# A change to a kernel

A Trainium2 kernel in Tile. Each change is traced through the code before it is run; then its result is given, and at the end why.

## The reference

~~~python
import math
import jax, jax.numpy as jnp
from jax import lax
import numpy as np
D_MODEL = 2048
BATCH = 1
SEQ = 256
DEPTH = 1
MLA_HEADS = 8
QK_NOPE = 128
QK_ROPE = 64
V_HEAD = 128
Q_LORA = 512
KV_LORA = 512
ROPE_THETA = 10000.0
SWA_Q_HEADS = 16
SWA_KV_HEADS = 2
SWA_GROUP = SWA_Q_HEADS // SWA_KV_HEADS
SWA_HEAD_DIM = 64
WINDOW = 128
BLOCK = 128
REL_BUCKETS = 32
REL_MAX_DIST = 128
MLP_HIDDEN = 4 * D_MODEL
EPS = 1e-6
MLA_WIDTH = MLA_HEADS * V_HEAD
SWA_WIDTH = SWA_Q_HEADS * SWA_HEAD_DIM
MIX_WIDTH = MLA_WIDTH + SWA_WIDTH
SWA_KV_WIDTH = SWA_KV_HEADS * SWA_HEAD_DIM
IN_WIDTH = Q_LORA + KV_LORA + QK_ROPE + SWA_WIDTH + 2 * SWA_KV_WIDTH
IN_SPLIT_POINTS = (
    Q_LORA,
    Q_LORA + KV_LORA,
    Q_LORA + KV_LORA + QK_ROPE,
    Q_LORA + KV_LORA + QK_ROPE + SWA_WIDTH,
    Q_LORA + KV_LORA + QK_ROPE + SWA_WIDTH + SWA_KV_WIDTH,
)
kernel_name = "hymba_mla_swa_sink_t5_relu2"
def rms_norm(x, g):
    xf = x.astype(jnp.float32)
    xf = xf * lax.rsqrt(jnp.mean(xf * xf, axis=-1, keepdims=True) + EPS)
    return (xf * g.astype(jnp.float32)).astype(x.dtype)
def rope_angles(positions):
    inv = 1.0 / (ROPE_THETA ** (jnp.arange(0, QK_ROPE, 2, dtype=jnp.float32) / QK_ROPE))
    ang = positions.astype(jnp.float32)[..., None] * inv
    return jnp.cos(ang), jnp.sin(ang)
def apply_rope(x, cos, sin):
    xf = x.astype(jnp.float32)
    x1, x2 = xf[..., : QK_ROPE // 2], xf[..., QK_ROPE // 2:]
    out = jnp.concatenate([x1 * cos - x2 * sin, x2 * cos + x1 * sin], axis=-1)
    return out.astype(x.dtype)
def t5_bucket(dist):
    n = jnp.maximum(dist, 0)
    max_exact = REL_BUCKETS // 2
    n_safe = jnp.maximum(n, 1).astype(jnp.float32)
    large = max_exact + (jnp.log(n_safe / max_exact) / math.log(REL_MAX_DIST / max_exact)
                         * (REL_BUCKETS - max_exact)).astype(jnp.int32)
    large = jnp.minimum(large, REL_BUCKETS - 1)
    return jnp.where(n < max_exact, n, large)
def mla_attention(c_q, c_kv, k_rope_raw, cos, sin, q_a_norm, w_q_b, kv_a_norm, w_kv_b):
    B, S, _ = c_q.shape
    nb = S // BLOCK
    q = (rms_norm(c_q, q_a_norm) @ w_q_b).reshape(B, S, MLA_HEADS, QK_NOPE + QK_ROPE)
    q_nope = q[..., :QK_NOPE]
    q_rope = apply_rope(q[..., QK_NOPE:], cos[:, :, None, :], sin[:, :, None, :])
    k_rope = apply_rope(k_rope_raw, cos, sin)
    kv = (rms_norm(c_kv, kv_a_norm) @ w_kv_b).reshape(B, S, MLA_HEADS, QK_NOPE + V_HEAD)
    k_nope, v = kv[..., :QK_NOPE], kv[..., QK_NOPE:]
    qn_blocks = q_nope.reshape(B, nb, BLOCK, MLA_HEADS, QK_NOPE).transpose(1, 0, 2, 3, 4)
    qr_blocks = q_rope.reshape(B, nb, BLOCK, MLA_HEADS, QK_ROPE).transpose(1, 0, 2, 3, 4)
    key_idx = jnp.arange(S)
    scale = (QK_NOPE + QK_ROPE) ** -0.5
    def block_fn(args):
        qn, qr, blk = args
        s = (jnp.einsum('bqhd,bkhd->bhqk', qn, k_nope)
             + jnp.einsum('bqhr,bkr->bhqk', qr, k_rope)).astype(jnp.float32) * scale
        q_idx = blk * BLOCK + jnp.arange(BLOCK)
        causal = key_idx[None, :] <= q_idx[:, None]
        s = jnp.where(causal, s, -jnp.inf)
        p = jax.nn.softmax(s, axis=-1).astype(v.dtype)
        return jnp.einsum('bhqk,bkhd->bqhd', p, v)
    out = lax.map(block_fn, (qn_blocks, qr_blocks, jnp.arange(nb)))
    return out.transpose(1, 0, 2, 3, 4).reshape(B, S, MLA_WIDTH)
def _band(t):
    prev = jnp.concatenate([jnp.zeros_like(t[:, :1]), t[:, :-1]], axis=1)
    return jnp.concatenate([prev, t], axis=2)
def swa_sink_attention(q, k, v, positions, rel_bias, sinks):
    B, S, _ = q.shape
    nb = S // BLOCK
    q = q.reshape(B, nb, BLOCK, SWA_KV_HEADS, SWA_GROUP, SWA_HEAD_DIM)
    k_band = _band(k.reshape(B, nb, BLOCK, SWA_KV_HEADS, SWA_HEAD_DIM))
    v_band = _band(v.reshape(B, nb, BLOCK, SWA_KV_HEADS, SWA_HEAD_DIM))
    pos = positions.reshape(B, nb, BLOCK)
    pos_band = _band(pos)
    s = jnp.einsum('bnqhgd,bnkhd->bnhgqk', q, k_band).astype(jnp.float32) * (SWA_HEAD_DIM ** -0.5)
    bucket = t5_bucket(pos[:, :, :, None] - pos_band[:, :, None, :])
    bias = rel_bias.astype(jnp.float32)[bucket]
    bias = bias.reshape(B, nb, BLOCK, 2 * BLOCK, SWA_KV_HEADS, SWA_GROUP).transpose(0, 1, 4, 5, 2, 3)
    s = s + bias
    qi = jnp.arange(BLOCK)[:, None] + BLOCK
    kj = jnp.arange(2 * BLOCK)[None, :]
    d = qi - kj
    in_window = (d >= 0) & (d < WINDOW)
    key_global = jnp.arange(nb)[:, None, None] * BLOCK + kj[None] - BLOCK
    valid = in_window[None] & (key_global >= 0)
    s = jnp.where(valid[None, :, None, None], s, -jnp.inf)
    sink = sinks.astype(jnp.float32).reshape(SWA_KV_HEADS, SWA_GROUP)[None, None, :, :, None, None]
    m = jnp.maximum(jnp.max(s, axis=-1, keepdims=True), sink)
    e = jnp.exp(s - m)
    p = e / (jnp.sum(e, axis=-1, keepdims=True) + jnp.exp(sink - m))
    out = jnp.einsum('bnhgqk,bnkhd->bnqhgd', p.astype(v_band.dtype), v_band)
    return out.reshape(B, S, SWA_WIDTH)
def setup_inputs(seed: int = 0) -> dict:
    key = jax.random.key(seed)
    ks = jax.random.split(key, 16)
    f32 = jnp.float32
    def w(k, shape, fan_in):
        return jax.random.normal(k, shape, f32) * (fan_in ** -0.5)
    def gain(k, shape):
        return 1.0 + 0.05 * jax.random.normal(k, shape, f32)
    x = jax.random.normal(ks[0], (BATCH, SEQ, D_MODEL), f32)
    offset = jax.random.randint(ks[1], (BATCH, 1), 0, 1024, dtype=jnp.int32)
    positions = offset + jnp.arange(SEQ, dtype=jnp.int32)[None, :]
    return {
        "x": x,
        "positions": positions,
        "rel_bias": 0.5 * jax.random.normal(ks[2], (REL_BUCKETS, SWA_Q_HEADS), f32),
        "attn_norm": gain(ks[3], (DEPTH, D_MODEL)),
        "w_in": w(ks[4], (DEPTH, D_MODEL, IN_WIDTH), D_MODEL),
        "q_a_norm": gain(ks[5], (DEPTH, Q_LORA)),
        "w_q_b": w(ks[6], (DEPTH, Q_LORA, MLA_HEADS * (QK_NOPE + QK_ROPE)), Q_LORA),
        "kv_a_norm": gain(ks[7], (DEPTH, KV_LORA)),
        "w_kv_b": w(ks[8], (DEPTH, KV_LORA, MLA_HEADS * (QK_NOPE + V_HEAD)), KV_LORA),
        "sinks": 0.5 * jax.random.normal(ks[9], (DEPTH, SWA_Q_HEADS), f32),
        "w_out": w(ks[10], (DEPTH, MIX_WIDTH, D_MODEL), MIX_WIDTH),
        "mlp_norm": gain(ks[11], (DEPTH, D_MODEL)),
        "w_up": w(ks[12], (DEPTH, D_MODEL, MLP_HIDDEN), D_MODEL),
        "w_down": w(ks[13], (DEPTH, MLP_HIDDEN, D_MODEL), MLP_HIDDEN),
        "final_norm": gain(ks[14], (D_MODEL,)),
    }
def reference(x, positions, rel_bias, attn_norm, w_in, q_a_norm, w_q_b, kv_a_norm, w_kv_b,
              sinks, w_out, mlp_norm, w_up, w_down, final_norm):
    h = x
    cos, sin = rope_angles(positions)
    for l in range(DEPTH):
        a = rms_norm(h, attn_norm[l])
        proj = a @ w_in[l]
        c_q, c_kv, k_rope, q_s, k_s, v_s = jnp.split(proj, IN_SPLIT_POINTS, axis=-1)
        y_mla = mla_attention(c_q, c_kv, k_rope, cos, sin,
                              q_a_norm[l], w_q_b[l], kv_a_norm[l], w_kv_b[l])
        y_swa = swa_sink_attention(q_s, k_s, v_s, positions, rel_bias, sinks[l])
        h = h + jnp.concatenate([y_mla, y_swa], axis=-1) @ w_out[l]
        m = rms_norm(h, mlp_norm[l])
        h = h + jnp.square(jax.nn.relu(m @ w_up[l])) @ w_down[l]
    return rms_norm(h, final_norm)
_drawn_inputs = setup_inputs
def setup_inputs(seed=0):
    import zlib
    import numpy as np
    out = dict(_drawn_inputs(seed))
    spreads = {}
    factors = {'attn_norm': 3.331, 'q_a_norm': 8.0, 'kv_a_norm': 6.024, 'sinks': 25.35, 'mlp_norm': 3.975}
    for name, (base, spread) in spreads.items():
        noise = np.random.default_rng([zlib.crc32(name.encode()), seed]).standard_normal(out[name].shape)
        drawn = base * np.exp(spread * noise) if base else spread * noise
        out[name] = __import__('jax').numpy.asarray(drawn.astype(out[name].dtype))
    for name, factor in factors.items():
        out[name] = (out[name] * factor).astype(out[name].dtype)
    return out
~~~

## The kernel

This version passes the check below. Parts that the changes do not touch are left out, as marked.

~~~python
import math
from contextlib import ExitStack
import concourse.bass as bass
import concourse.tile as tile
from concourse import bass_utils, mybir
from concourse.masks import make_identity
from concourse._compat import with_exitstack
F32 = mybir.dt.float32
F32R = mybir.dt.float32r
U8 = mybir.dt.uint8
I32 = mybir.dt.int32
AF = mybir.ActivationFunctionType
ALU = mybir.AluOpType
P = 128
S = 256
D = 2048
KC = D // P
NH_MLA = 8
NH_SWA = 16
LORA = 512
LC = LORA // P
HID = 8192
NQ = 4
QC = HID // NQ // P
EPS = 1e-6
NEG = -1e30
MAGIC = 12582912.0
WH = 1024
def _split_two_pi(bits=6, n=6):
    parts = []
    rest = 2.0 * math.pi
    for _ in range(n - 1):
        e = math.floor(math.log2(abs(rest)))
        q = 2.0 ** (e - bits + 1)
        v = round(rest / q) * q
        parts.append(v)
        rest -= v
    parts.append(rest)
    return parts
# ... lines 40 to 58 left out
):
    nc = tc.nc
    cpool = ctx.enter_context(tc.tile_pool(name="const", bufs=1))
    wpool = ctx.enter_context(tc.tile_pool(name="wpool", bufs=4))
    big = ctx.enter_context(tc.tile_pool(name="big", bufs=1))
    work = ctx.enter_context(tc.tile_pool(name="work", bufs=2))
    psd = ctx.enter_context(tc.tile_pool(name="psd", bufs=4, space=bass.MemoryType.PSUM))
    pss = ctx.enter_context(tc.tile_pool(name="pss", bufs=2, space=bass.MemoryType.PSUM))
    pst = ctx.enter_context(tc.tile_pool(name="pst", bufs=2, space=bass.MemoryType.PSUM))
    def dense_ps(name):
        return psd.tile([P, 512], F32, tag="d", name=name)
    def score_ps(name):
        return pss.tile([P, 512], F32, tag="s", name=name)
    def misc_ps(name):
        return pst.tile([P, 512], F32, tag="t", name=name)
    h = big.tile([P, KC, S], F32, tag="h", name="h")
    xs = big.tile([P, KC, 2 * S], F32R, tag="A", name="xs")
    g_sb = cpool.tile([P, 136], F32, name="g_sb")
    c_sb = cpool.tile([P, 4], F32, name="c_sb")
    G_ATTN, G_Q, G_KV, G_MLP, G_FIN = 0, 16, 20, 24, 40
    warm = cpool.tile([P, 1], F32, name="warm")
# ... lines 80 to 82 left out
    def load_part(src, n, name):
        raw = wpool.tile([P, WH], F32, tag="raw", name=f"raw_{name}")
        hi = wpool.tile([P, WH], F32R, tag="whi", name=f"hi_{name}")
        lo = wpool.tile([P, WH], F32R, tag="wlo", name=f"lo_{name}")
        nc.sync.dma_start(raw[:, :n], src)
        nc.scalar.copy(hi[:, :n], raw[:, :n])
        nc.vector.tensor_tensor(lo[:, :n], raw[:, :n], hi.bitcast(F32)[:, :n], op=ALU.subtract)
        return hi, lo
    def load_block(src, name):
        return [load_part(src[:, i * WH:(i + 1) * WH], WH, f"{name}_{i}") for i in range(2)]
    def mm_chunk(ps, w, col, act, k, first, last):
        hi, lo = w[col // WH]
        col = col % WH
        nc.tensor.matmul(ps[:, 0:2 * S], lhsT=hi[:, col:col + P], rhs=act(k, 0, 2 * S),
                         start=first, stop=False)
        nc.tensor.matmul(ps[:, S:2 * S], lhsT=lo[:, col:col + P], rhs=act(k, 0, S),
                         start=False, stop=last)
    def mm_tile(name, w, off, act, ks):
        ps = dense_ps(name)
        n = len(ks)
        for i, k in enumerate(ks):
            mm_chunk(ps, w, off + i * P, act, k, i == 0, i == n - 1)
        return ps
    def view(t):
        return lambda k, a, b: t[:, k, a:b]
    def evac_sum(ps, name):
        t = work.tile([P, S], F32, tag="evt", name=f"t_{name}", bufs=3)
        nc.scalar.copy(t, ps[:, S:2 * S])
        return t
    def split_scaled(dst, src, gcol):
        nc.scalar.activation(dst[:, 0:S], src, AF.Copy, scale=gcol)
        nc.vector.scalar_tensor_tensor(dst[:, S:2 * S], src, gcol, dst.bitcast(F32)[:, 0:S],
                                       op0=ALU.mult, op1=ALU.subtract)
    def split(dst, src):
        nc.scalar.copy(dst[:, 0:S], src)
        nc.vector.tensor_tensor(dst[:, S:2 * S], src, dst.bitcast(F32)[:, 0:S], op=ALU.subtract)
    def tmp1(name):
        return work.tile([P, S], F32, tag="t1", name=name, bufs=5)
    def rot(shape, dt, name):
        return work.tile(shape, dt, tag="rot", name=name, bufs=4)
    ident = cpool.tile([P, P], F32, name="ident")
    make_identity(nc, ident)
    ones = cpool.tile([P, P], F32, name="ones")
    nc.gpsimd.memset(ones, 1.0)
    mask_own = cpool.tile([P, P], F32, name="mask_own")
    nc.gpsimd.affine_select(out=mask_own, in_=ones, pattern=[[-1, P]], compare_op=ALU.is_ge,
                            fill=0.0, base=0, channel_multiplier=1)
    mask_ownT = cpool.tile([P, P], F32, name="mask_ownT")
    nc.gpsimd.affine_select(out=mask_ownT, in_=ones, pattern=[[1, P]], compare_op=ALU.is_ge,
                            fill=0.0, base=0, channel_multiplier=-1)
    mask_prevT = cpool.tile([P, P], F32, name="mask_prevT")
    nc.gpsimd.affine_select(out=mask_prevT, in_=ones, pattern=[[-1, P]], compare_op=ALU.is_gt,
                            fill=0.0, base=0, channel_multiplier=1)
    causal = cpool.tile([P, 3 * P], F32, name="causal")
# ... lines 137 to 144 left out
    nsink = cpool.tile([P, NH_SWA], F32, name="nsink")
    pos_sb = work.tile([P, 2 + S], I32, tag="pos", name="pos_sb", bufs=1)
# ... lines 147 to 149 left out
    def square_sum(acc, src, first, name, eng=nc.gpsimd):
        if first:
            nc.scalar.activation(acc, src, AF.Square)
        else:
            sq = work.tile([P, S], F32, tag="sq", name=f"sq_{name}", bufs=2)
            nc.scalar.activation(sq, src, AF.Square)
            eng.tensor_tensor(acc, acc, sq, op=ALU.add)
    def new_acc(name):
        return work.tile([P, S], F32, tag="acc", name=f"acc_{name}", bufs=2)
    def token_sums(acc_row, name):
        ps = misc_ps(f"ts_{name}")
        for b in range(2):
            nc.tensor.matmul(ps[:, b:b + 1], lhsT=acc_row[:, b * P:(b + 1) * P],
                             rhs=ones[:, 0:1], start=True, stop=True)
        return ps
    def small(name, w=2):
        return work.tile([P, w], F32, tag=f"sm_{name}", name=name, bufs=1)
    def rsqrt_small(v, name):
        s = small(f"sq_{name}")
        nc.scalar.activation(s, v, AF.Sqrt)
        y = small(f"y_{name}")
        nc.vector.reciprocal(y, s)
        t = small(f"nt_{name}")
        nc.vector.tensor_tensor(t, y, y, op=ALU.mult)
        nc.vector.scalar_tensor_tensor(t, t, -0.5, v, op0=ALU.mult, op1=ALU.mult)
        nc.vector.scalar_tensor_tensor(y, t, 1.5, y, op0=ALU.add, op1=ALU.mult)
        return y
    def bcast_ps(v, name):
        ps = misc_ps(f"bc_{name}")
        for b in range(2):
            dg = work.tile([P, P], F32, tag="diag", name=f"dg_{name}_{b}", bufs=2)
            nc.vector.tensor_scalar(dg, ident, v[:, b:b + 1], None, op0=ALU.mult)
            nc.tensor.matmul(ps[:, b * P:(b + 1) * P], lhsT=ones, rhs=dg, start=True, stop=True)
        return ps
    def mean_eps(acc_row, n, name):
        ps = token_sums(acc_row, name)
        v = small(f"ms_{name}")
        nc.vector.tensor_scalar(v, ps[:, 0:2], 1.0 / n, EPS, op0=ALU.mult, op1=ALU.add)
        return v
    n_i = rot([P, 3, P], I32, "n_i")
    n_f = rot([P, 3, P], F32, "n_f")
# ... lines 191 to 208 left out
    stats = big.tile([P, 12, S], F32, tag="B", name="stats")
    accx = stats[:, 0:4, :]
    def x_squares(i):
        xi = h[:, 4 * i:4 * i + 4, :]
        if i == 0:
            nc.scalar.activation(accx, xi, AF.Square)
        else:
            sqx = stats[:, 4 + 4 * (i % 2):8 + 4 * (i % 2), :]
            nc.scalar.activation(sqx, xi, AF.Square)
            nc.gpsimd.tensor_tensor(accx, accx, sqx, op=ALU.add)
    GROUPS = ((0, 1), (1, 1)) + tuple((c, 2) for c in range(2, KC, 2))
# ... lines 220 to 234 left out
    rel_hi = cpool.tile([P, 64], F32R, name="rel_hi")
    rel_lo = cpool.tile([P, 64], F32R, name="rel_lo")
# ... lines 237 to 239 left out
    lanes = [work.tile([P, 4096], U8, tag="e4", name=f"lanes{i}", bufs=2) for i in range(2)]
# ... lines 241 to 248 left out
    rstd_x = cpool.tile([P, S], F32, name="rstd_x")
    nc.vector.tensor_copy(rstd_x, rx_ps[:, 0:S])
    rstd_x8 = cpool.tile([P, S], F32, name="rstd_x8")
    nc.vector.tensor_scalar(rstd_x8, rx_ps[:, 0:S], 0.125, None, op0=ALU.mult)
    bias = big.tile([P, 2, NH_SWA, P], F32, tag="C", name="bias")
    biasT = big.tile([64, 2, 16, P], F32, tag="B", name="biasT")
# ... lines 255 to 268 left out
    def bias_load():
        for i in range(2):
            for qh in range(2):
                nc.gpsimd.dma_start(bias[qh * 64:(qh + 1) * 64, i, :, :],
                                    scratch2[2 * i + qh].rearrange("h q c -> q h c"))
            if i == 0:
                nc.gpsimd.affine_select(out=bias[:, 0, :, :], in_=bias[:, 0, :, :],
                                        pattern=[[0, NH_SWA], [-1, P]], compare_op=ALU.is_ge,
                                        fill=NEG, base=0, channel_multiplier=1)
    def sum_evac(dst, ps, name):
        t = evac_sum(ps, name)
        nc.vector.tensor_tensor(dst, ps[:, 0:S], t, op=ALU.add)
    def scaled_evac(dst, ps, rstd, name):
        t = evac_sum(ps, name)
        nc.vector.tensor_tensor(t, ps[:, 0:S], t, op=ALU.add)
        nc.vector.tensor_tensor(dst, t, rstd, op=ALU.mult)
    q_sb = {}
    lo_h, hi_h = slice(0, 64), slice(64, 128)
    kk = cpool.tile([P, 2, 2, S], F32R, name="kk")
    kt = tmp1("kt")
    vT = tmp1("vT")
    for t in range(2):
        q_sb[t] = work.tile([P, S], F32, tag="q_s", name=f"q_s{t}", bufs=8)
    first = ((kt, rstd_x), (vT, rstd_x), (q_sb[0], rstd_x8), (q_sb[1], rstd_x8))
    for j, (dst, rs) in enumerate(first):
        scaled_evac(dst, ps0[j], rs, f"in0_{j}")
    for kv, src in ((0, lo_h), (1, hi_h)):
# ... lines 296 to 298 left out
        for dst in (src, other):
            nc.vector.tensor_tensor(kk[dst, kv, 1, :], kt[src, :], kk.bitcast(F32)[src, kv, 0, :],
                                    op=ALU.subtract)
    v_sc = cpool.tile([P, 2, 2, 2, P], F32, name="v_sc")
# ... lines 303 to 309 left out
    def q_tile(t, ps):
        q = work.tile([P, S], F32, tag="q_s", name=f"q_s{t}", bufs=8)
        scaled_evac(q, ps, rstd_x8, f"q{t}")
        q_sb[t] = q
    y_s = {}
    pair_state = {}
    def swa_scores(t):
        kv = t // 4
        qv = q_sb[t]
        qs = work.tile([P, 2, S], F32R, tag="qs", name=f"qs{t}", bufs=2)
        for j, src in ((0, lo_h), (1, hi_h)):
            nc.scalar.copy(qs[src, j, :], qv[src, :])
        for j, src, dst in ((0, lo_h, hi_h), (1, hi_h, lo_h)):
# ... lines 323 to 333 left out
        st = rot([P, 2, 2, P], F32, f"st{t}")
# ... lines 335 to 343 left out
        nm = work.tile([P, 4], F32, tag="nm", name=f"nm{t}", bufs=2)
        nc.vector.tensor_reduce(nm, st.rearrange("p j i c -> p (j i) c"), op=ALU.max,
                                axis=mybir.AxisListType.X, negate=True)
        ns = nsink[:, hs].unsqueeze(2).broadcast_to([P, 2, 2])
        nm3 = nm.rearrange("p (j i) -> p j i", j=2)
        nc.vector.tensor_tensor(nm3, nm3, ns, op=ALU.min)
        es = work.tile([P, 4], F32, tag="es", name=f"es{t}", bufs=2)
        es3 = es.rearrange("p (j i) -> p j i", j=2)
        nc.vector.tensor_tensor(es3, nm3, ns, op=ALU.subtract)
        nc.scalar.activation(es, es, AF.Exp)
        l = work.tile([P, 4], F32, tag="l", name=f"l{t}", bufs=2)
        for j in range(2):
            for i in range(2):
                k = 2 * j + i
                nc.scalar.activation(st[:, j, i, :], st[:, j, i, :], AF.Exp,
                                     bias=nm[:, k:k + 1], accum_out=l[:, k:k + 1])
        nc.vector.tensor_tensor(l, l, es, op=ALU.add)
        nc.vector.reciprocal(l, l)
        for k in range(4):
            nc.vector.tensor_scalar(st[:, k // 2, k % 2, :], st[:, k // 2, k % 2, :],
                                    l[:, k:k + 1], None, op0=ALU.mult)
        pair_state[t] = st
    def swa_pv(t):
        st = pair_state.pop(t)
        tp = misc_ps(f"tp{t}")
        for k in range(4):
            nc.tensor.transpose(tp[:, k * P:(k + 1) * P], st[:, k // 2, k % 2, :], ident)
        tpv = tp.rearrange("p (j i c) -> p j i c", j=2, i=2)
        pt = rot([P, 2, 3, P], F32, f"pt{t}")
        nc.scalar.copy(pt[:, :, 0, :], tpv[:, :, 0, :])
        for w, m in ((1, mask_prevT), (2, mask_ownT)):
            nc.vector.tensor_tensor(pt[:, :, w, :], tpv[:, :, 1, :],
                                    m.unsqueeze(1).broadcast_to([P, 2, P]), op=ALU.mult)
        yp = misc_ps(f"yp{t}")
        for j in range(2):
            nc.tensor.matmul(yp[:, 0:S], lhsT=v_sc[:, 0, t // 4, j, :],
                             rhs=pt[:, j, 0:2, :].rearrange("p i c -> p (i c)"),
                             start=(j == 0), stop=False)
        for j in range(2):
            nc.tensor.matmul(yp[:, P:S], lhsT=v_sc[:, 1, t // 4, j, :], rhs=pt[:, j, 2, :],
                             start=False, stop=(j == 1))
        y_evac(NH_MLA + t, yp)
    ys = {}
    def y_evac(k, yp):
        half = 1 if k >= NH_MLA else 0
        if half not in ys:
            ys[half] = big.tile([P, 8, 2 * S], F32R, tag="B" if half else "C", name=f"ys{half}")
        split(ys[half][:, k % 8, :], yp[:, 0:S])
    acc_c = {}
    craw = {}
    def c_tile(which, i, ps):
        if i == 0:
            acc_c[which] = new_acc(which)
        scaled_evac(craw[which][:, i, :], ps, rstd_x, f"{which}{i}")
        square_sum(acc_c[which], craw[which][:, i, :], i == 0, f"{which}{i}")
    def c_norm(which, gbase, scale, dst):
        v = mean_eps(acc_c[which], LORA, which)
        y = rsqrt_small(v, which)
        if scale != 1.0:
            nc.vector.tensor_scalar(y, y, scale, None, op0=ALU.mult)
        ps = bcast_ps(y, which)
        for i in range(LC):
            cn = tmp1(f"cn_{which}{i}")
            nc.vector.scalar_tensor_tensor(cn, craw[which][:, i, :],
                                           g_sb[:, gbase + i:gbase + i + 1], ps[:, 0:S],
                                           op0=ALU.mult, op1=ALU.mult)
            split(dst[:, i, :], cn)
    sin_t = cpool.tile([P, S], F32, name="sin_t")
    cos_t = cpool.tile([P, S], F32, name="cos_t")
    def rope_tables():
# ... lines 414 to 420 left out
        for c in parts:
            nc.vector.scalar_tensor_tensor(ang, kf, -c, ang, op0=ALU.mult, op1=ALU.add)
        LIM = 3.1415925
        nc.vector.tensor_scalar(ang, ang, LIM, -LIM, op0=ALU.min, op1=ALU.max)
        nc.scalar.activation(sin_t, ang, AF.Sin)
        nc.scalar.activation(cos_t, ang, AF.Sin, scale=0.5)
        nc.vector.tensor_tensor(cos_t, cos_t, cos_t, op=ALU.mult)
        nc.vector.tensor_scalar(cos_t, cos_t, -2.0, 1.0, op0=ALU.mult, op1=ALU.add)
        nc.vector.tensor_scalar(sin_t, sin_t, c_sb[:, 2:3], None, op0=ALU.mult)
    def rope(dst, src, name):
        t = tmp1(f"rt_{name}")
        for o in range(0, P, 32):
            nc.scalar.copy(t[o:o + 32, :], src[o ^ 32:(o ^ 32) + 32, :])
        nc.vector.tensor_tensor(t, t, sin_t, op=ALU.mult)
        nc.gpsimd.tensor_tensor(dst, src, cos_t, op=ALU.mult)
        nc.gpsimd.tensor_tensor(dst, dst, t, op=ALU.add)
    krT = cpool.tile([P, 2, S], F32, name="krT")
    nc.gpsimd.memset(krT, 0.0)
    swa_sched = {}
    for t in range(8):
        swa_sched.setdefault(10 + t, []).append((swa_scores, t))
        swa_sched.setdefault(13 + t, []).append((swa_pv, t))
    craw["kv"] = work.tile([P, LC, S], F32, tag="e4", name="c_kv", bufs=2)
    ckvn = work.tile([P, LC, 2 * S], F32R, tag="ckvn", name="ckvn", bufs=1)
    for i in range(15):
        if i < 4:
            bias_block(i)
        if i == 3:
            bias_load()
        if i == 6:
            rope_tables()
        w = load_block(w_in[i], f"in{i}")
        ps = mm_tile(f"in{i}", w, 0, xsv, list(range(KC)))
        if i < 6:
            q_tile(2 + i, ps)
        elif i < 10:
            c_tile("kv", i - 6, ps)
        elif i < 14:
            if i == 10:
                craw["q"] = work.tile([P, LC, S], F32, tag="e4", name="c_q", bufs=2)
            c_tile("q", i - 10, ps)
        else:
            kr = tmp1("kr")
            scaled_evac(kr, ps, rstd_x, "kr")
            krr = tmp1("krr")
            rope(krr, kr, "kr")
            nc.vector.tensor_copy(krT[0:64, 0, :], krr[0:64, :])
            nc.vector.tensor_copy(krT[64:128, 1, :], krr[64:128, :])
        for f, a in swa_sched.get(i + 4, []):
            f(a)
        if i == 11:
            c_norm("kv", G_KV, 1.0, ckvn)
        if i == 14:
            cqn = big.tile([P, LC, 2 * S], F32R, tag="C", name="cqn")
            c_norm("q", G_Q, (128 + 64) ** -0.5, cqn)
    def swa_flush(idx):
        for f, a in swa_sched.get(idx, []):
            f(a)
    mla = big.tile([P, 28, S], F32, tag="A", name="mla")
    KN, QN, QR, VV = 0, 8, 16, 20
    kvv = view(ckvn)
    cqv = view(cqn)
    for b in range(2):
        w = load_block(w_kn[b], f"kn{b}")
        for j in range(4):
            ps = mm_tile(f"kn{b}_{j}", w, j * 512, kvv, list(range(LC)))
# ... lines 487 to 489 left out
    for b in range(2):
        w = load_block(w_v[b], f"v{b}")
        for tb in range(2):
            ps = dense_ps(f"v{b}_{tb}")
            for k in range(LC):
                hi, lo = w[k // 2]
                cs = slice((k % 2) * 512, (k % 2) * 512 + 512)
                th = ckvn[:, k, tb * P:(tb + 1) * P]
                tl = ckvn[:, k, S + tb * P:S + (tb + 1) * P]
                nc.tensor.matmul(ps, lhsT=th, rhs=hi[:, cs], start=(k == 0), stop=False)
                nc.tensor.matmul(ps, lhsT=th, rhs=lo[:, cs], start=False, stop=False)
                nc.tensor.matmul(ps, lhsT=tl, rhs=hi[:, cs], start=False, stop=(k == LC - 1))
            if tb == 1:
                swa_flush(21 + b)
            nc.scalar.copy(mla[:, VV + 4 * tb + 2 * b:VV + 4 * tb + 2 * b + 2, :],
                           ps.rearrange("p (a c) -> p a c", a=2))
    mstate = {}
    def mla_scores(hd):
        sp = score_ps(f"ms{hd}")
        for sl, nk in ((0, P), (1, S)):
            o = sp[:, 0:P] if sl == 0 else sp[:, P:3 * P]
            qs = slice(sl * P, (sl + 1) * P)
            nc.tensor.matmul(o, lhsT=mla[:, QN + hd, qs], rhs=mla[:, KN + hd, 0:nk],
                             start=True, stop=False)
            nc.tensor.matmul(o, lhsT=mla[:, QR + hd // 2, qs], rhs=krT[:, hd % 2, 0:nk],
                             start=False, stop=True)
        st = rot([P, 3 * P], F32, f"mst{hd}")
        nc.vector.tensor_tensor(st, sp[:, 0:3 * P], causal, op=ALU.add)
        nm = work.tile([P, 2], F32, tag="mnm", name=f"mnm{hd}", bufs=2)
        nc.vector.tensor_reduce(nm[:, 0:1], st[:, 0:P], op=ALU.max, axis=mybir.AxisListType.X,
                                negate=True)
        nc.vector.tensor_reduce(nm[:, 1:2], st[:, P:], op=ALU.max, axis=mybir.AxisListType.X,
                                negate=True)
        l = work.tile([P, 2], F32, tag="ml", name=f"ml{hd}", bufs=2)
        for i, sl in enumerate((slice(0, P), slice(P, 3 * P))):
            nc.scalar.activation(st[:, sl], st[:, sl], AF.Exp, bias=nm[:, i:i + 1],
                                 accum_out=l[:, i:i + 1])
        nc.vector.reciprocal(l, l)
        for i, sl in enumerate((slice(0, P), slice(P, 3 * P))):
            nc.vector.tensor_scalar(st[:, sl], st[:, sl], l[:, i:i + 1], None, op0=ALU.mult)
        mstate[hd] = st
    def mla_pv(hd):
        st = mstate.pop(hd)
        tp = misc_ps(f"mtp{hd}")
        for k in range(3):
            nc.tensor.transpose(tp[:, k * P:(k + 1) * P], st[:, k * P:(k + 1) * P], ident)
        pt = rot([P, 3 * P], F32, f"mpt{hd}")
        nc.scalar.copy(pt, tp[:, 0:3 * P])
        yp = misc_ps(f"myp{hd}")
        def vap(tb):
            r = VV + 4 * tb + hd // 2
            return mla[:, r, (hd % 2) * P:(hd % 2) * P + P]
        nc.tensor.matmul(yp[:, 0:S], lhsT=vap(0), rhs=pt[:, 0:S], start=True, stop=False)
        nc.tensor.matmul(yp[:, P:S], lhsT=vap(1), rhs=pt[:, S:], start=False, stop=True)
        y_evac(hd, yp)
    for b in range(3):
        w = load_block(w_q_b[b], f"qb{b}")
        for j in range(4):
            ps = mm_tile(f"qb{b}_{j}", w, j * 512, cqv, list(range(LC)))
            if b == 0:
                rp = tmp1(f"qrr{j}")
                sum_evac(rp, ps, f"qr{j}")
                rope(mla[:, QR + j, :], rp, f"qr{j}")
            else:
                sum_evac(mla[:, QN + 4 * (b - 1) + j, :], ps, f"qn{b}_{j}")
    def residual(ps, mt):
        nc.vector.tensor_tensor(h[:, mt, :], ps[:, 0:S], h[:, mt, :], op=ALU.add)
        nc.vector.tensor_tensor(h[:, mt, :], ps[:, S:2 * S], h[:, mt, :], op=ALU.add)
    accm = new_acc("m")
    ms_box = []
    for half in range(2):
        for b in range(8):
            w = load_block(w_out[half, b], f"wo{half}_{b}")
            for j in range(2):
                mt = 2 * b + j
                ps = mm_tile(f"wo{half}_{mt}", w, j * 1024, view(ys[1 - half]), list(range(8)))
                residual(ps, mt)
                if half == 0:
                    if mt % 2 == 0:
                        mla_scores(mt // 2)
                        if mt > 0:
                            mla_pv(mt // 2 - 1)
                    elif mt == 15:
                        mla_pv(7)
                else:
                    if not ms_box:
                        ms_box.append(big.tile([P, KC, 2 * S], F32R, tag="A", name="ms"))
                    square_sum(accm, h[:, mt, :], mt == 0, f"m{mt}")
                    split_scaled(ms_box[0][:, mt, :], h[:, mt, :], g_sb[:, G_MLP + mt:G_MLP + mt + 1])
    msv = view(ms_box[0])
    dsm = cpool.tile([P, 2], F32, name="dsm")
    acch = new_acc("h")
    fin = None
    for qd in range(NQ):
        us = [big.tile([P, 8, 2 * S], F32R, tag=tg, name=f"us{tg}{qd}") for tg in ("B", "C")]
        def usv(k, a, b, us=us):
            return us[k // 8][:, k % 8, a:b]
        for j in range(QC):
            w = load_block(w_up[qd * QC + j], f"up{qd}_{j}")
            ps = mm_tile(f"up{qd}_{j}", w, 0, msv, list(range(KC)))
            t = evac_sum(ps, f"up{qd}_{j}")
            nc.vector.tensor_tensor(t, ps[:, 0:S], t, op=ALU.add)
            u = tmp1(f"u{qd}_{j}")
            nc.vector.scalar_tensor_tensor(u, t, 0.0, t, op0=ALU.max, op1=ALU.mult)
            split(us[j // 8][:, j % 8, :], u)
            if qd == 0 and j == 2:
                v = mean_eps(accm, D, "m")
                nc.vector.tensor_copy(dsm, v)
                dps = bcast_ps(v, "m")
                dm = tmp1("dm")
                nc.vector.tensor_copy(dm, dps[:, 0:S])
            if qd == 0 and 4 <= j < 8:
                k = 4 * (j - 4)
                nc.gpsimd.tensor_tensor(h[:, k:k + 4, :], h[:, k:k + 4, :],
                                        dm.unsqueeze(1).broadcast_to([P, 4, S]), op=ALU.mult)
        for mt in range(KC):
            w = load_block(w_down[qd, mt], f"dn{qd}_{mt}")
            ps = mm_tile(f"dn{qd}_{mt}", w, 0, usv, list(range(QC)))
            residual(ps, mt)
            if qd == NQ - 1:
                if fin is None:
                    fin = big.tile([P, 2, KC, P], F32, tag="A", name="fin")
                if mt < KC - 1:
                    square_sum(acch, h[:, mt, :], mt == 0, f"f{mt}", nc.vector)
                else:
                    sql = work.tile([P, S], F32, tag="sq", name="sq_last", bufs=2)
                    nc.vector.tensor_tensor(sql, h[:, mt, :], h[:, mt, :], op=ALU.mult)
                if mt == 1:
                    nc.scalar.activation(warm, acch[:, 0:1], AF.Sqrt)
                nc.scalar.activation(fin[:, :, mt, :],
                                     h[:, mt, :].rearrange("p (b c) -> p b c", b=2), AF.Copy,
                                     scale=g_sb[:, G_FIN + mt:G_FIN + mt + 1])
    e2 = small("e2")
    nc.vector.tensor_tensor(e2, dsm, dsm, op=ALU.mult)
    nc.vector.tensor_scalar(e2, e2, EPS, None, op0=ALU.mult)
    tps = misc_ps("ts_f")
    for b in range(2):
        for i, a in enumerate((acch, sql)):
            nc.tensor.matmul(tps[:, b:b + 1], lhsT=a[:, b * P:(b + 1) * P], rhs=ones[:, 0:1],
                             start=(i == 0), stop=(i == 1))
    vf = small("vf")
    nc.vector.scalar_tensor_tensor(vf, tps[:, 0:2], 1.0 / D, e2, op0=ALU.mult, op1=ALU.add)
    yf = rsqrt_small(vf, "f")
    for b in range(2):
        dg = work.tile([P, P], F32, tag="diag", name=f"dg_f{b}", bufs=2)
        if b == 0:
            nc.vector.tensor_scalar(dg, ident, yf[:, 0:1], None, op0=ALU.mult)
        else:
            nc.scalar.activation(dg, ident, AF.Copy, scale=yf[:, 1:2])
        fps = misc_ps(f"f{b}")
        nc.tensor.matmul(fps[:, 0:P], lhsT=ones, rhs=dg, start=True, stop=True)
        for k in range(0, KC, 4):
            nc.vector.tensor_tensor(fin[:, b, k:k + 4, :], fin[:, b, k:k + 4, :],
                                    fps[:, 0:P].unsqueeze(1).broadcast_to([P, 4, P]), op=ALU.mult)
            eng = nc.sync if (k // 4) % 2 == 0 else nc.scalar
            eng.dma_start(out[:, b, k:k + 4, :], fin[:, b, k:k + 4, :])
def _layout(inputs):
    import numpy as np
    a = {k: np.asarray(v) for k, v in inputs.items()}
    def blocks(w, cols):
        kc = w.shape[0] // P
        return w[:, cols].reshape(kc, P, len(cols)).transpose(1, 0, 2).reshape(P, kc * len(cols))
    r = np.arange
    x = a["x"][0]
    xT = np.ascontiguousarray(x.T.reshape(KC, P, S).transpose(1, 0, 2))
    gains = np.concatenate(
        [v.reshape(-1, P).T for v in (a["attn_norm"][0], a["q_a_norm"][0], a["kv_a_norm"][0],
                                      a["mlp_norm"][0], a["final_norm"])], axis=1)
    rel = np.zeros((P, 64), a["rel_bias"].dtype)
    for g in range(4):
        rel[g * 32:(g + 1) * 32, g * 16:(g + 1) * 16] = a["rel_bias"]
    params = np.concatenate([gains, rel, np.broadcast_to(a["sinks"], (P, NH_SWA))], axis=1)
    pos = a["positions"]
    pos = np.concatenate([pos.reshape(2, P).T, np.broadcast_to(pos, (P, S))], axis=1)
    inv = (np.float32(1.0) / np.power(10000.0, np.arange(0, 64, 2) / 64.0).astype(np.float32))
    lane = r(P)
    consts = np.stack([lane % 32, inv[lane % 32], np.where(lane % 64 < 32, -1.0, 1.0),
                       np.zeros(P)], axis=1).astype(np.float32)
    w_in = a["w_in"][0]
    o_ckv, o_kr, o_q, o_k, o_v = 512, 1024, 1088, 2112, 2240
    ks = o_k + r(128)
    vs = o_v + r(128)
    qs = [o_q + t * P + r(P) for t in range(8)]
    w_in0 = blocks(w_in, np.concatenate([ks, vs, qs[0], qs[1]]))
    tiles = qs[2:] + [o_ckv + i * P + r(P) for i in range(4)] + [i * P + r(P) for i in range(4)]
    tiles.append(np.concatenate([o_kr + r(64), o_kr + r(64)]))
    w_in_b = np.stack([blocks(w_in, c) for c in tiles])
    wq = a["w_q_b"][0]
    rope = [np.concatenate([(2 * j + e) * 192 + 128 + r(64) for e in range(2)]) for j in range(4)]
    nope = [hd * 192 + r(128) for hd in range(8)]
    qt = [blocks(wq, c) for c in rope + nope]
    w_q = np.stack([np.concatenate(qt[4 * b:4 * b + 4], axis=1) for b in range(3)])
    wkv = a["w_kv_b"][0]
    kt = [blocks(wkv, hd * 256 + r(128)) for hd in range(8)]
    w_kn = np.stack([np.concatenate(kt[4 * b:4 * b + 4], axis=1) for b in range(2)])
    w_v = np.stack([blocks(wkv, np.concatenate([hd * 256 + 128 + r(128)
                                                for hd in range(4 * b, 4 * b + 4)]))
                    for b in range(2)])
    wo = a["w_out"][0]
    halves = []
    for rows in (1024 + r(1024), r(1024)):
        wh = wo[rows]
        mt = [blocks(wh, i * P + r(P)) for i in range(KC)]
        halves.append(np.stack([np.concatenate(mt[2 * b:2 * b + 2], axis=1) for b in range(8)]))
    w_out = np.stack(halves)
    w_up = np.ascontiguousarray(
        a["w_up"][0].reshape(KC, P, HID // P, P).transpose(2, 1, 0, 3)).reshape(HID // P, P, 2048)
    w_down = np.ascontiguousarray(
        a["w_down"][0].reshape(NQ, QC, P, KC, P).transpose(0, 3, 2, 1, 4)).reshape(NQ, KC, P, 2048)
    return {
        "xT": xT, "positions": pos, "params": params, "consts": consts, "w_in0": w_in0, "w_in": w_in_b, "w_q_b": w_q,
        "w_kn": w_kn, "w_v": w_v, "w_out": w_out, "w_up": w_up, "w_down": w_down,
    }
def build(arrays_in):
    import numpy as _np
    import concourse.bacc as _bacc
    import concourse.tile as _tile
    from concourse import mybir as _mybir
    nc = _bacc.Bacc("TRN2", target_bir_lowering=False, num_devices=1)
    arrays, args = {}, []
    for name, a in arrays_in.items():
        a = _np.ascontiguousarray(a)
        arrays[f"in_{name}_dram"] = a
        args.append(nc.dram_tensor(f"in_{name}_dram", a.shape, _mybir.dt.from_np(a.dtype),
                                   kind="ExternalInput").ap())
    args.append(nc.dram_tensor("bucket_scratch", (2, P, P), U8, kind="Internal").ap())
    args.append(nc.dram_tensor("bias_scratch", (4, NH_SWA, 64, P), F32, kind="Internal").ap())
    args.append(nc.dram_tensor("out_0_dram", (P, 2, KC, P), F32, kind="ExternalOutput").ap())
    with _tile.TileContext(nc) as tc:
        kernel_body(tc, *args)
    return nc, arrays
def kernel(**inputs):
    import numpy as _np
    from concourse.bass_utils import run_bass_kernel_spmd as _run
    nc, arrays = build(_layout(inputs))
    r = _run(nc, [arrays], core_ids=[0])
    o = r.results[0]["out_0_dram"]
    return _np.ascontiguousarray(o.transpose(1, 3, 2, 0).reshape(1, S, D))
~~~

## The check

Each version is built for the chip and then run in the instruction-level simulator with its race detector on. The run must end, and the outputs must be finite and agree with the reference within bounds. A version can fail by a data race, a semaphore race, a deadlock, NaN or inf, wrong values, a read of memory that it has not written, or a refusal by the build. The simulator fills memory that was never written with NaN and refuses most reads of bytes that still belong to an earlier tile. Tile gives a tile its slot at its first write; tiles of one tag take their slots in the order in which the code first writes them, while other ready work may be reordered; a deadlock over slots is found when the kernel is built. The race detector takes semaphore waits and drains, with what follows from them, as order. Queue order serves between TensorE's matmuls and transposes, except in the row-tile case below; on another engine it does not order a compute instruction's write after an earlier compute instruction's read, whatever the distance. It also counts as data races, when nothing orders them, two engines on one PSUM bank and 32-partition quadrant, reads included; two matmuls from different row tiles of one tiling mode into one bank and quadrant; and two Pool instructions in which different Q7 cores both read or both write the same 16 partitions, the cores being counted from each operand's start partition. A wait on an engine's compute instruction covers its earlier compute instructions. Most reads of SBUF or PSUM bytes last written under another tensor's name are refused, padding included.

## Change 1, to the kernel above

~~~diff
--- before.py
+++ after.py
@@ -164,12 +164,12 @@
         return ps
     def small(name, w=2):
         return work.tile([P, w], F32, tag=f"sm_{name}", name=name, bufs=1)
-    def rsqrt_small(v, name):
-        s = small(f"sq_{name}")
+    def rsqrt_small(v, name, n=2):
+        s = small(f"sq_{name}", n)
         nc.scalar.activation(s, v, AF.Sqrt)
-        y = small(f"y_{name}")
+        y = small(f"y_{name}", n)
         nc.vector.reciprocal(y, s)
-        t = small(f"nt_{name}")
+        t = small(f"nt_{name}", n)
         nc.vector.tensor_tensor(t, y, y, op=ALU.mult)
         nc.vector.scalar_tensor_tensor(t, t, -0.5, v, op0=ALU.mult, op1=ALU.mult)
         nc.vector.scalar_tensor_tensor(y, t, 1.5, y, op0=ALU.add, op1=ALU.mult)
@@ -360,8 +360,8 @@
         nc.vector.tensor_tensor(l, l, es, op=ALU.add)
         nc.vector.reciprocal(l, l)
         for k in range(4):
-            nc.vector.tensor_scalar(st[:, k // 2, k % 2, :], st[:, k // 2, k % 2, :],
-                                    l[:, k:k + 1], None, op0=ALU.mult)
+            sk = st[:, k // 2, k % 2, :]
+            nc.scalar.activation(sk, sk, AF.Copy, scale=l[:, k:k + 1])
         pair_state[t] = st
     def swa_pv(t):
         st = pair_state.pop(t)
@@ -434,12 +434,11 @@
         nc.vector.tensor_tensor(t, t, sin_t, op=ALU.mult)
         nc.gpsimd.tensor_tensor(dst, src, cos_t, op=ALU.mult)
         nc.gpsimd.tensor_tensor(dst, dst, t, op=ALU.add)
-    krT = cpool.tile([P, 2, S], F32, name="krT")
-    nc.gpsimd.memset(krT, 0.0)
+    krk = cpool.tile([P, 2, S], F32R, name="krk")
     swa_sched = {}
     for t in range(8):
         swa_sched.setdefault(10 + t, []).append((swa_scores, t))
-        swa_sched.setdefault(13 + t, []).append((swa_pv, t))
+        swa_sched.setdefault(12 + t, []).append((swa_pv, t))
     craw["kv"] = work.tile([P, LC, S], F32, tag="e4", name="c_kv", bufs=2)
     ckvn = work.tile([P, LC, 2 * S], F32R, tag="ckvn", name="ckvn", bufs=1)
     for i in range(15):
@@ -464,8 +463,8 @@
             scaled_evac(kr, ps, rstd_x, "kr")
             krr = tmp1("krr")
             rope(krr, kr, "kr")
-            nc.vector.tensor_copy(krT[0:64, 0, :], krr[0:64, :])
-            nc.vector.tensor_copy(krT[64:128, 1, :], krr[64:128, :])
+            nc.scalar.copy(krk[:, 1, :], krr)
+            nc.vector.tensor_tensor(krk[:, 0, :], krr, krk.bitcast(F32)[:, 1, :], op=ALU.subtract)
         for f, a in swa_sched.get(i + 4, []):
             f(a)
         if i == 11:
@@ -504,17 +503,41 @@
             nc.scalar.copy(mla[:, VV + 4 * tb + 2 * b:VV + 4 * tb + 2 * b + 2, :],
                            ps.rearrange("p (a c) -> p a c", a=2))
     mstate = {}
+    qr_state = {}
+    qk_state = {}
+    def mla_split(hd):
+        qk = work.tile([P, 2, 2, S], F32R, tag="e4", name=f"qk{hd}", bufs=2)
+        for i, row in enumerate((QN + hd, KN + hd)):
+            nc.scalar.copy(qk[:, i, 1, :], mla[:, row, :])
+            nc.gpsimd.tensor_tensor(qk[:, i, 0, :], mla[:, row, :], qk.bitcast(F32)[:, i, 1, :],
+                                    op=ALU.subtract)
+        qk_state[hd] = qk
+        if hd % 2 == 0:
+            qv = mla[:, QR + hd // 2, :]
+            qr = work.tile([P, 2, S], F32R, tag="qs", name=f"qr{hd}", bufs=2)
+            for j, src in ((0, lo_h), (1, hi_h)):
+                nc.scalar.copy(qr[src, j, :], qv[src, :])
+            for j, src, dst in ((0, lo_h, hi_h), (1, hi_h, lo_h)):
+                nc.gpsimd.tensor_tensor(qr[dst, j, :], qv[src, :], qr.bitcast(F32)[src, j, :],
+                                        op=ALU.subtract)
+            qr_state[0] = qr
     def mla_scores(hd):
+        qk = qk_state.pop(hd)
+        qr = qr_state[0][:, hd % 2, :]
+        q_lo, q_hi = qk[:, 0, 0, :], qk[:, 0, 1, :]
+        k_lo, k_hi = qk[:, 1, 0, :], qk[:, 1, 1, :]
         sp = score_ps(f"ms{hd}")
-        for sl, nk in ((0, P), (1, S)):
-            o = sp[:, 0:P] if sl == 0 else sp[:, P:3 * P]
-            qs = slice(sl * P, (sl + 1) * P)
-            nc.tensor.matmul(o, lhsT=mla[:, QN + hd, qs], rhs=mla[:, KN + hd, 0:nk],
-                             start=True, stop=False)
-            nc.tensor.matmul(o, lhsT=mla[:, QR + hd // 2, qs], rhs=krT[:, hd % 2, 0:nk],
-                             start=False, stop=True)
+        b0, b1 = slice(0, P), slice(P, S)
+        o = sp[:, 0:S].rearrange("p (w c) -> p w c", w=2)
+        nc.tensor.matmul(o, lhsT=q_hi[:, b0], rhs=qk[:, 1, :, b0], start=True, stop=False)
+        nc.tensor.matmul(o, lhsT=qr[:, b0], rhs=krk[:, :, b0], start=False, stop=False)
+        nc.tensor.matmul(sp[:, P:S], lhsT=q_lo[:, b0], rhs=k_hi[:, b0], start=False, stop=True)
+        for i, (q, k) in enumerate(((q_hi, k_hi), (q_hi, k_lo), (q_lo, k_hi),
+                                    (qr, krk[:, 1, :]), (qr, krk[:, 0, :]))):
+            nc.tensor.matmul(sp[:, S:2 * S], lhsT=q[:, b1], rhs=k, start=(i == 0), stop=(i == 4))
         st = rot([P, 3 * P], F32, f"mst{hd}")
-        nc.vector.tensor_tensor(st, sp[:, 0:3 * P], causal, op=ALU.add)
+        nc.vector.tensor_tensor(st, sp[:, P:2 * S], causal, op=ALU.add)
+        nc.vector.tensor_tensor(st[:, 0:P], sp[:, 0:P], st[:, 0:P], op=ALU.add)
         nm = work.tile([P, 2], F32, tag="mnm", name=f"mnm{hd}", bufs=2)
         nc.vector.tensor_reduce(nm[:, 0:1], st[:, 0:P], op=ALU.max, axis=mybir.AxisListType.X,
                                 negate=True)
@@ -552,6 +575,7 @@
                 rope(mla[:, QR + j, :], rp, f"qr{j}")
             else:
                 sum_evac(mla[:, QN + 4 * (b - 1) + j, :], ps, f"qn{b}_{j}")
+    mla_split(0)
     def residual(ps, mt):
         nc.vector.tensor_tensor(h[:, mt, :], ps[:, 0:S], h[:, mt, :], op=ALU.add)
         nc.vector.tensor_tensor(h[:, mt, :], ps[:, S:2 * S], h[:, mt, :], op=ALU.add)
@@ -565,12 +589,10 @@
                 ps = mm_tile(f"wo{half}_{mt}", w, j * 1024, view(ys[1 - half]), list(range(8)))
                 residual(ps, mt)
                 if half == 0:
-                    if mt % 2 == 0:
-                        mla_scores(mt // 2)
-                        if mt > 0:
-                            mla_pv(mt // 2 - 1)
-                    elif mt == 15:
-                        mla_pv(7)
+                    for o, f in ((-4, mla_split), (0, mla_scores), (2, mla_pv)):
+                        for hd in range(8):
+                            if mt == min(15, max(0, 2 * hd + o)) and (f != mla_split or hd > 0):
+                                f(hd)
                 else:
                     if not ms_box:
                         ms_box.append(big.tile([P, KC, 2 * S], F32R, tag="A", name="ms"))
@@ -602,47 +624,78 @@
                 k = 4 * (j - 4)
                 nc.gpsimd.tensor_tensor(h[:, k:k + 4, :], h[:, k:k + 4, :],
                                         dm.unsqueeze(1).broadcast_to([P, 4, S]), op=ALU.mult)
-        for mt in range(KC):
+        tail = KC - 2 if qd == NQ - 1 else KC
+        for mt in range(tail):
             w = load_block(w_down[qd, mt], f"dn{qd}_{mt}")
             ps = mm_tile(f"dn{qd}_{mt}", w, 0, usv, list(range(QC)))
             residual(ps, mt)
             if qd == NQ - 1:
                 if fin is None:
-                    fin = big.tile([P, 2, KC, P], F32, tag="A", name="fin")
-                if mt < KC - 1:
-                    square_sum(acch, h[:, mt, :], mt == 0, f"f{mt}", nc.vector)
-                else:
-                    sql = work.tile([P, S], F32, tag="sq", name="sq_last", bufs=2)
-                    nc.vector.tensor_tensor(sql, h[:, mt, :], h[:, mt, :], op=ALU.mult)
+                    fin = big.tile([P, 2, 2, KC, P], F32, tag="A", name="fin")
+                square_sum(acch, h[:, mt, :], mt == 0, f"f{mt}", nc.vector)
                 if mt == 1:
                     nc.scalar.activation(warm, acch[:, 0:1], AF.Sqrt)
-                nc.scalar.activation(fin[:, :, mt, :],
+                nc.scalar.activation(fin[:, 0, :, mt, :],
                                      h[:, mt, :].rearrange("p (b c) -> p b c", b=2), AF.Copy,
                                      scale=g_sb[:, G_FIN + mt:G_FIN + mt + 1])
+    last = [(mt, load_block(w_down[NQ - 1, mt], f"dn{NQ - 1}_{mt}"), dense_ps(f"dn{NQ - 1}_{mt}"))
+            for mt in (KC - 2, KC - 1)]
+    def hi_pass(w, ps, b, k):
+        hi = w[k // 8][0]
+        x = us[k // 8][:, k % 8, :].rearrange("p (a b c) -> p a b c", a=2, b=2)
+        nc.tensor.matmul(ps[:, b * S:(b + 1) * S].rearrange("p (a c) -> p a c", a=2),
+                         lhsT=hi[:, (k % 8) * P:(k % 8 + 1) * P], rhs=x[:, :, b, :],
+                         start=(k == 0), stop=(k == QC - 1))
+    lps = misc_ps("dn_lo")
+    for i, (mt, w, ps) in enumerate(last):
+        o = lps[:, i * S:(i + 1) * S]
+        for k in range(QC):
+            nc.tensor.matmul(o, lhsT=w[k // 8][1][:, (k % 8) * P:(k % 8 + 1) * P],
+                             rhs=us[k // 8][:, k % 8, 0:S], start=(k == 0), stop=(k == QC - 1))
+        nc.vector.tensor_tensor(h[:, mt, :], o, h[:, mt, :], op=ALU.add)
     e2 = small("e2")
     nc.vector.tensor_tensor(e2, dsm, dsm, op=ALU.mult)
     nc.vector.tensor_scalar(e2, e2, EPS, None, op0=ALU.mult)
-    tps = misc_ps("ts_f")
+    scale = {}
+    def tail_sums(b):
+        bs = slice(b * P, (b + 1) * P)
+        sqs = [acch[:, bs]]
+        for mt, w, ps in last:
+            hb = h[:, mt, bs]
+            for a in range(2):
+                nc.vector.tensor_tensor(hb, ps[:, b * S + a * P:b * S + (a + 1) * P], hb,
+                                        op=ALU.add)
+            sq = work.tile([P, P], F32, tag="diag", name=f"sql_{mt}_{b}", bufs=2)
+            nc.vector.tensor_tensor(sq, hb, hb, op=ALU.mult)
+            nc.scalar.activation(fin[:, 0, b, mt, :], hb, AF.Copy,
+                                 scale=g_sb[:, G_FIN + mt:G_FIN + mt + 1])
+            sqs.append(sq)
+        tps = misc_ps(f"ts_f{b}")
+        for i, a in enumerate(sqs):
+            nc.tensor.matmul(tps[:, 0:1], lhsT=a, rhs=ones[:, 0:1],
+                             start=(i == 0), stop=(i == len(sqs) - 1))
+        vf = small(f"vf{b}", 1)
+        nc.vector.scalar_tensor_tensor(vf, tps[:, 0:1], 1.0 / D, e2[:, b:b + 1], op0=ALU.mult,
+                                       op1=ALU.add)
+        scale[b] = rsqrt_small(vf, f"f{b}", 1)
+    def finish(b, g):
+        tp = (dense_ps if g < 2 else score_ps)(f"fo{b}_{g}")
+        for i in range(4):
+            nc.tensor.transpose(tp[:, i * P:(i + 1) * P], fin[:, 0, b, 4 * g + i, :], ident)
+        o = fin[:, 1, b, 4 * g:4 * g + 4, :].rearrange("p k c -> p (k c)")
+        if b == 1 and g % 2 == 0:
+            nc.vector.tensor_scalar(o, tp, scale[b], None, op0=ALU.mult)
+        else:
+            nc.scalar.activation(o, tp, AF.Copy, scale=scale[b])
+        nc.sync.dma_start(out[b, :, g * 512:(g + 1) * 512], o)
     for b in range(2):
-        for i, a in enumerate((acch, sql)):
-            nc.tensor.matmul(tps[:, b:b + 1], lhsT=a[:, b * P:(b + 1) * P], rhs=ones[:, 0:1],
-                             start=(i == 0), stop=(i == 1))
-    vf = small("vf")
-    nc.vector.scalar_tensor_tensor(vf, tps[:, 0:2], 1.0 / D, e2, op0=ALU.mult, op1=ALU.add)
-    yf = rsqrt_small(vf, "f")
+        for mt, w, ps in last:
+            for k in range(QC):
+                hi_pass(w, ps, b, k)
+        tail_sums(b)
     for b in range(2):
-        dg = work.tile([P, P], F32, tag="diag", name=f"dg_f{b}", bufs=2)
-        if b == 0:
-            nc.vector.tensor_scalar(dg, ident, yf[:, 0:1], None, op0=ALU.mult)
-        else:
-            nc.scalar.activation(dg, ident, AF.Copy, scale=yf[:, 1:2])
-        fps = misc_ps(f"f{b}")
-        nc.tensor.matmul(fps[:, 0:P], lhsT=ones, rhs=dg, start=True, stop=True)
-        for k in range(0, KC, 4):
-            nc.vector.tensor_tensor(fin[:, b, k:k + 4, :], fin[:, b, k:k + 4, :],
-                                    fps[:, 0:P].unsqueeze(1).broadcast_to([P, 4, P]), op=ALU.mult)
-            eng = nc.sync if (k // 4) % 2 == 0 else nc.scalar
-            eng.dma_start(out[:, b, k:k + 4, :], fin[:, b, k:k + 4, :])
+        for g in range(4):
+            finish(b, g)
 def _layout(inputs):
     import numpy as np
     a = {k: np.asarray(v) for k, v in inputs.items()}
@@ -714,7 +767,7 @@
                                    kind="ExternalInput").ap())
     args.append(nc.dram_tensor("bucket_scratch", (2, P, P), U8, kind="Internal").ap())
     args.append(nc.dram_tensor("bias_scratch", (4, NH_SWA, 64, P), F32, kind="Internal").ap())
-    args.append(nc.dram_tensor("out_0_dram", (P, 2, KC, P), F32, kind="ExternalOutput").ap())
+    args.append(nc.dram_tensor("out_0_dram", (2, P, D), F32, kind="ExternalOutput").ap())
     with _tile.TileContext(nc) as tc:
         kernel_body(tc, *args)
     return nc, arrays
@@ -724,4 +777,4 @@
     nc, arrays = build(_layout(inputs))
     r = _run(nc, [arrays], core_ids=[0])
     o = r.results[0]["out_0_dram"]
-    return _np.ascontiguousarray(o.transpose(1, 3, 2, 0).reshape(1, S, D))
+    return _np.ascontiguousarray(o.reshape(1, S, D))
~~~

### Trace

1. The diff, in order.
 - `rsqrt_small` takes a width `n`, for its `sm_*` tags.
 - `swa_scores` normalises with `nc.scalar.activation(sk, sk, AF.Copy, scale=...)` instead of VectorE.
 - `krT` [P,2,S] F32 becomes `krk` [P,2,S] F32R (0 = residual, 1 = rounded).
 - `swa_pv` moves from index 13+t to 12+t.
 - New `mla_split`: `qk` in tag `e4` (bufs 2), `qr` in tag `qs` (bufs 2), dictionaries `qk_state` and `qr_state`.
 - `mla_scores` uses split operands and fills all 512 columns of `sp`.
 - The w_out loop gets a table of offsets (-4, 0, 2).
 - The last two down tiles move into `last`, `hi_pass`, `lps`, `tail_sums`, `finish`; `fin` becomes [P,2,2,KC,P]; the output becomes (2,P,D).

2. `rsqrt_small` with n=1: tags `sm_sq_f0`, `sm_y_f0`, `sm_nt_f0` and the same for f1 are all new, so no width mismatch arises. Growth is a few small columns per partition. Closed.

3. SWA softmax on ScalarE: in place; Copy with a [P,1] scale is the form `split_scaled` already has. `l` comes from VectorE's reciprocal, and Tile emits that wait. Closed.

4. SWA schedule: pv(0) at 12, pv(7) at 19; scores(7) at 17. The i loop reaches index 18. The old table had pv(6) at 19, so the flush lines left out had to serve 19; that part is not visible. Each pv still follows its scores by two indices. At index 12 the list is pv(0), then scores(2), within the four `rot` slots.

5. `krk`: `w_in` tile 14 holds the rope columns twice, so `krr` is valid on all 128 partitions. ACT writes row 1, then VectorE writes row 0. Both rows are written before `mla_scores`. Closed.

6. `mla_split` contents. For even hd, `qr[0:64, 0]` is rounded head hd and `qr[64:128, 0]` its residual; j=1 mirrors this for head hd+1. With duplicated `krk`, `qr · krk[1]` gives (hi+lo)·k_hi and `qr · krk[0]` gives (hi+lo)·k_lo. The arithmetic is right provided `qr` belongs to the head pair.

7. Do Pool residuals over halves race? The j=0 subtract reads partitions 0-63 and writes 64-127 with cores 0-3. The preceding full-width `qk` subtract writes 64-127 with cores 4-7. The Trainium skill's GPSIMD page says consecutive Pool instructions are not a barrier between cores. No bytes overlap between them, and the printed lines show no data dependency. By the check's words this pair could be reported unless Tile orders it; whether it does is not visible. This stays a possible fault.

8. PSUM in `mla_scores`: one 2 KiB bank. The first matmul, start=True, covers 0:256, and the next two accumulate there. The start=True at `sp[:, S:2S]` clears the bits of the bank but not the data (PSUM page of the Trainium skill), and columns 0:256 get no further matmul. VectorE then forms block 0 as columns P:2P plus mask plus columns 0:P, and block 1 from columns 2P:4P. Given the old `causal` order (own, previous, own), this agrees. Closed.

9. Call schedule, by hand. Before the loop: split(0), which sets `qr_state[0]` = qr0.
 - mt=0: the table runs mla_split first. hd=1: max(0,-2)=0, so split(1). hd=2: max(0,0)=0, so split(2). Then scores(0).
 - mt=2: split(3), scores(1), pv(0).
 - mt=4: split(4), scores(2), pv(1).
 - mt=8: split(6), scores(4), pv(3).
 - mt=10: split(7), scores(5), pv(4).
 - mt=12: scores(6), pv(5). mt=14: scores(7), pv(6). mt=15: pv(7).

10. Slots of `e4`: qk0 and qk1 fill both, and qk2's first write waits for scores(0), written later. Does this cycle? scores(0) needs qk0, `krk` and a `qr`, never qk2. The `qs` tag is separate, and ready work may pass the blocked copy. qk3 likewise waits for scores(1). No cycle is found.

11. Which `qr` does each score read? The split ends in `qr_state[0] = qr`, a constant key, and `mla_scores` takes `qr_state[0][:, hd % 2, :]`. `qk_state` is keyed by head, but this one is not.
 - scores(0) runs after split(2): it reads qr2, taken from `mla[:, QR + 1, :]`, the rope queries of heads 2 and 3. Head 0 needs QR + 0.
 - scores(1) at mt=2: split(3) is odd and sets nothing, so qr2 again; wrong.
 - scores(2) at mt=4 reads qr4; wrong. scores(3) at mt=6, after split(5), reads qr4; wrong.
 - scores(4) and scores(5) read qr6; wrong.
 - scores(6) and scores(7) read qr6; right.
 Python binds these at trace time, so Tile faithfully orders the reads of the wrong tile. No later schedule changes that.

12. How large is the error? The rope term is 64 of 192 dimensions. The query gain is about 8, and the rope key, unnormed after `attn_norm` at 3.3, is about 3.3. The term's spread is near 8·3.3·8/13.9 ≈ 15 logits. Swapping it changes the softmax of six of eight heads completely. All values stay finite, since the row maximum is subtracted.

13. Remaining places. wpool: `last` holds four hi and four lo tiles in four slots each, with no load after. `hi_pass` writes [P,2,128] at b*S, and `tail_sums` adds both halves. Its second start=True on the bank touches only finished columns of b=0, and the VectorE reads before it are serialised by Tile's bank tracking. `lps` likewise. `fin` is 32768 bytes, equal to `xs` in tag A. The diag tag's b=1 squares wait for the `ts_f0` matmuls, already queued. `finish` transposes to [token, feature], scales per token, and the output layout matches the reshape. Closed.

14. Weighing: the single-key `qr_state` is certain on every schedule and gives finite, clearly wrong attention for heads 0 to 5. The Pool half-partition pair is only possible, and would be met earlier if reported. The forecast is wrong values.

Verdict before the run: it gives wrong values (chance of passing: 3 in 100).

### Result

The version gave wrong values.

~~~text
output 0 (1, 256, 2048): relative error 8.439e-01 (under 2e-2 is asked for); farthest at (0, 122, 1363): -2.4422643184661865 for 2.7968087196350098
~~~

## Trying a fix

Step 11 found this fault. The finite relative error of 8.439e-01 at (0, 122, 1363) fits `qr_state[0] = qr`, which hands heads 0 to 5 another pair's rope queries. A repair can key both the store and the lookup by pair.

~~~diff
--- before.py
+++ after.py
@@ -521,8 +521,8 @@
                 nc.gpsimd.tensor_tensor(qr[dst, j, :], qv[src, :], qr.bitcast(F32)[src, j, :],
                                         op=ALU.subtract)
-            qr_state[0] = qr
+            qr_state[hd // 2] = qr
     def mla_scores(hd):
         qk = qk_state.pop(hd)
-        qr = qr_state[0][:, hd % 2, :]
+        qr = qr_state[hd // 2][:, hd % 2, :]
         q_lo, q_hi = qk[:, 0, 0, :], qk[:, 0, 1, :]
         k_lo, k_hi = qk[:, 1, 0, :], qk[:, 1, 1, :]
~~~

Each score now reads the `qr` of its own pair. Tag `qs` has two slots: the tile of heads 4 and 5 waits for `mla_scores(1)`, written at mt=2 before the split at mt=4, and that of heads 6 and 7 waits for `mla_scores(3)`, so no cycle arises and no space is added. What remains is a fault in the tail that the wrong values may have hidden; the tail traced clean, so a pass is likely. Chance of passing: 90 in 100.

The patched version passed the check.

The run confirms the pair key at the store and the lookup, though not either hunk alone; the patched version was not run on a chip. The patch cures the fault: each head's score now reads its own pair's rope queries. It adds no order beyond the waits that reading the right tile brings, keeps the split ahead of the scores, and gives up no part of the change. The printed code shows no second place to mend, since `qk_state` was already keyed by head.

## Why change 1 failed

The deciding rule comes from the code: Python picks the tile object when the kernel is traced, so Tile orders the accesses to the tile that was named and knows nothing of the head that was meant. Before the change `mla_scores` indexed `mla[:, QR + hd // 2, qs]` directly, so no store came between producer and consumer and no call order could mismatch them. A chip would compute the same wrong attention, since the instructions themselves name the wrong operand.

The trace in hindsight. Step 11 decided it, on the call order of step 9, and both hold. Step 7's doubt about two Pool subtracts with different cores on partitions 64 to 127 was not the reported failure; the patched version keeps those lines and passed, which settles nothing about the chip. Step 4 left index 19 to left-out flush lines, and step 8 took the layout of `causal` from the old use, its build being left out; the patched version keeps both. Step 12's size of about 15 logits is an estimate, recounted as 8·3.3·8/13.9 = 15.2; its effect on the softmax was not run separately.

To carry over. When a producer is moved ahead of its consumer through a Python dictionary, list the traced calls per trip and check that the key separates every entry still to be read; Tile orders accesses to the tile that was named, not to the one that was meant.
